# A change to a kernel

A Trainium2 kernel in raw Bass. Each change is traced through the code before it is run; then its result is given, and at the end why.

## The inputs

From the reference program:

~~~python
D_MODEL = 1024
BATCH = 1
SEQ = 1024
DEPTH = 1
DEC_BATCH = 8
DEC_SEQ = 1
PAST_LEN = 8192
PAGE_SIZE = 128
MIX_WIDTH = D_MODEL
HEAD_DIM = 64
RWKV_WIDTH = MIX_WIDTH // 2
RWKV_HEADS = RWKV_WIDTH // HEAD_DIM
RWKV_DECAY_LORA = 64
RWKV_A_LORA = 64
RWKV_GATE_LORA = 128
RWKV_GN_EPS = 64e-5
SWA_WIDTH = MIX_WIDTH - RWKV_WIDTH
SWA_HEADS = SWA_WIDTH // HEAD_DIM
SWA_KV_HEADS = 2
SWA_GROUP = SWA_HEADS // SWA_KV_HEADS
WINDOW = 128
ROPE_THETA = 10000.0
ATTN_SCALE = HEAD_DIM ** -0.5
D_FF = 2816
CONV_WIDTH = 3
NORM_EPS = 1e-6
MASK_VALUE = -1e30
RWKV_SIZES = (RWKV_WIDTH, RWKV_WIDTH, RWKV_WIDTH, RWKV_DECAY_LORA, RWKV_A_LORA, RWKV_GATE_LORA)
RWKV_COLS = sum(RWKV_SIZES)
SWA_SIZES = (SWA_WIDTH, SWA_KV_HEADS * HEAD_DIM, SWA_KV_HEADS * HEAD_DIM)
PROJ_COLS = RWKV_COLS + sum(SWA_SIZES)
kernel_name = 'hymba_rwkv7_swa_sink_convffn_step'
~~~

The reference program's inputs, by name, type and shape:

~~~text
x_prompt: float32 [1, 1024, 1024]
x_sample: float32 [8, 1, 1024]
state_rwkv_wkv: float32 [1, 8, 8, 64, 64]
state_rwkv_shift: float32 [1, 8, 1792]
cache_swa_k: float32 [1, 8, 128, 2, 64]
cache_swa_v: float32 [1, 8, 128, 2, 64]
state_ffn_conv: float32 [1, 8, 2, 5632]
c_prompt: float32 [1, 1024]
c_sample: float32 [8, 1024]
w_ada: float32 [1, 1024, 6144]
b_ada: float32 [1, 6144]
norm_pre_mix: float32 [1, 1024]
norm_post_mix: float32 [1, 1024]
norm_pre_ffn: float32 [1, 1024]
norm_post_ffn: float32 [1, 1024]
w_in: float32 [1, 1024, 2560]
rwkv_mu: float32 [1, 1792]
rwkv_w0: float32 [1, 512]
rwkv_w_up: float32 [1, 64, 512]
rwkv_a0: float32 [1, 512]
rwkv_a_up: float32 [1, 64, 512]
rwkv_g_up: float32 [1, 128, 512]
rwkv_k_k: float32 [1, 512]
rwkv_k_a: float32 [1, 512]
rwkv_r_k: float32 [1, 8, 64]
rwkv_ln_w: float32 [1, 512]
rwkv_ln_b: float32 [1, 512]
swa_sinks: float32 [1, 8]
w_out: float32 [1, 1024, 1024]
ffn_w_up: float32 [1, 1024, 5632]
ffn_conv_w: float32 [1, 3, 5632]
ffn_conv_b: float32 [1, 5632]
ffn_w_down: float32 [1, 2816, 1024]
~~~

## The kernel

This version passes the check below. Parts that the changes do not touch are left out, as marked.

~~~python
from contextlib import ExitStack
import numpy as np
import concourse.bass as bass
from concourse import mybir
F32 = mybir.dt.float32
F32R = mybir.dt.float32r
U32 = mybir.dt.uint32
BF16 = mybir.dt.bfloat16
ALU = mybir.AluOpType
ACT = mybir.ActivationFunctionType
AX = mybir.AxisListType
P = 128
D = 1024
KD = D // P
T = 1024
NS = 8
N = T + NS
# ... lines 18 to 24 left out
FC = FF // P
CW = 3
C = 64
NCH = T // C
NT = T // P
PW = N + 2
PO = 2
# ... lines 32 to 37 left out
BLK = 16
# ... lines 39 to 47 left out
def columns(table):
    at, n = {}, 0
    for name, width in table:
        at[name] = (n, n + width)
# ... lines 52 to 54 left out
PARAM_AT, PARAM_N = columns(PARAMS)
def build_program(nc, io):
    ctx = ExitStack()
    with ctx:
# ... lines 59 to 82 left out
        (PT,), REM = place([("PT", [P, PC, PW], F32)], PT0)
# ... lines 84 to 88 left out
        (S4, PR, VA, Kf, Vf, KTs, kvrow, sS, sP, sPT, mx, nm, sk, den, rd), at = place([
            ("S4", [P, 4, 4, 2 * P], F32), ("PR", [P, 2, 4, 2, P], F32),
            ("VA", [P, NT, P], F32), ("Kf", [P, NS, P], F32), ("Vf", [P, NS, P], F32), ("KTs", [P, NS, P], F32),
            ("kvrow", [NS, 2, P], F32), ("sS", [P, 64], F32), ("sP", [64, P], F32), ("sPT", [P, 64], F32),
            ("mx", [P, 4, 4], F32), ("nm", [P, 4, 4], F32), ("sk", [P, 4, 4], F32), ("den", [P, 4, 4], F32),
            ("rd", [P, 4, 4], F32)], REM)
# ... lines 95 to 97 left out
        (VJ, EB, VI, BN, KN, vTm, LT, MkT, DA, dtmp), at = place([
            ("VJ", [P, 2, NCH, C], F32), ("EB", [P, N + 64], F32), ("VI", [P, 2, NCH, C], F32), ("BN", [P, 2, NCH, C], F32),
            ("KN", [P, 2, NCH, C], F32), ("vTm", [P, NCH, C], F32), ("LT", [P, NCH, C], F32), ("MkT", [P, NCH, C], F32),
            ("DA", [P, BLK, BLK], F32), ("dtmp", [P, 64], F32)], REM)
        assert at <= RING - 3 * 4 * T
        (UNI, KB, Dm, DT, MP), at = place([
            ("UNI", [P, 7, NCH, C], F32), ("KB", [P, NCH, C], F32), ("Dm", [P, NCH, C], F32), ("DT", [P, NCH, C], F32),
            ("MP", [P, NCH, C], F32)], RING - 3 * 4 * T)
        Aff, R, Alpha = (UNI[:, 0], UNI[:, 4]), (UNI[:, 1], UNI[:, 3]), UNI[:, 2]
        AFF_R, READS = (UNI[:, 0:2], UNI[:, 3:5]), (UNI[:, 1:3], UNI[:, 2:4])
        ST, ET = UNI[:, 5], UNI[:, 6]
        VJ, VI, BN, KN, vTm, LT, MkT, KB, Dm, DT, MP = (x[:] for x in (VJ, VI, BN, KN, vTm, LT, MkT, KB, Dm, DT, MP))
        bT, NbT = (BN[:, 0], BN[:, 1]), (BN[:, 1], BN[:, 0])
        kTm, NkT = (KN[:, 0], KN[:, 1]), (KN[:, 1], KN[:, 0])
        Bx, Beta = EB[:, 0:N], EB[:, 0:T].rearrange("p (u c) -> p u c", c=C)
# ... lines 113 to 115 left out
        (TE, DW, SMP), at = place([("TE", [P, BLK, 32], F32), ("DW", [P, BLK, BLK], F32),
            ("SMP", [P, NJ, 6, NS], F32)], FB)
        keep = nc.alloc_sbuf_tensor_at("keep", [P, T], BF16, offset=base + at)
        (V6, V32, Osm, sa), at = place([
            ("V6", [P, 6, HD], F32), ("V32", [P, 32], F32), ("Osm", [P, 32], F32), ("sa", [P, 32], F32)], at)
# ... lines 121 to 124 left out
        F4, F3 = PT[:, 18, PO:PW], PT[:, 19, PO:PW]
# ... lines 126 to 145 left out
        ps = ctx.enter_context(nc.psum_tensor("ps", [P, 8, 512], F32))
# ... lines 147 to 165 left out
        ones, ident, bones = const("ones"), const("ident"), const("headsum")
        dve_step, act_step = sem("dve_step"), sem("act_step")
# ... lines 168 to 171 left out
        sq_ready, sumsq_ready, std_ready = sem("sq_ready"), sem("sumsq_ready"), sem("std_ready")
        sq_used = sem("sq_used")
        h_ready, h_hi, h_lo = sem("h_ready"), sem("h_hi"), sem("h_lo")
        w_hi, w_lo = sem("w_hi"), sem("w_lo")
        proj_ready, proj_out = sem("proj_ready"), sem("proj_out")
# ... lines 177 to 209 stand in the diff
            if j == 0:
                pieces = [x for x in pieces if x[0] not in of_chain]
            if j == NJ - 1:
                out, n = [], 0
                for x in pieces:
# ... lines 215 to 221 stand in the diff
                        out.append(x)
                assert n == SAMPLE_STEPS - 1
                pieces = out
            return pieces
        def half_count(j, half):
            return 2 * j + half + 1
        SIGNALS = {
            "unit_mm": {"values": ["p_values"], "p1a": ["p1a_mm"], "p1b": ["p1b_mm"], "p0": ["p0_mm"], "p2a": ["p2a_mm"],
                        "p2b": ["p2b_mm"], "W1": ["W1_mm"], "X": ["X_mm"], "J1": ["J1_mm"], "J2": ["J2_mm"], "J3": ["J3_mm"],
                        "Q": ["Q_mm"], "EO": ["EO_mm"], "AR": ["AR_mm"]},
            "unit_act": {"values": ["v_tokens"], "low": ["diag_out"], "p1b": ["bt_out"], "p0": ["at_out"], "p2b": ["kt_out"],
                         "W1": ["w1_out"], "spread": ["d_ready", "dt_ready"], "X": ["x_out"], "Q": ["q_out"],
                         "EO": ["e_out", "o_part"]},
            "unit_dve": {"low": ["md_out", "low_out"], "nbt": ["nbt_out"], "mnk": ["mkt_out", "nkt_out"],
# ... lines 236 to 242 stand in the diff
        COUNTS, HOME = {}, {}
        for group, told in SIGNALS.items():
            total = 0
            for j in range(-1, NJ + 1):
                for piece, x in order(j):
# ... lines 248 to 251 left out
        def signal(name):
            return s(HOME[name])
        def nth(name, count):
            return s(HOME[name]), COUNTS[name][count - 1]
# ... lines 256 to 267 left out
        def _(sp):
            def dma(dst, src, signal):
                return nc.sync.dma_start(dst, src).then_inc(signal, 16)
# ... lines 271 to 389 left out
        def _(pe):
# ... lines 391 to 468 left out
            def values(i):
# ... lines 470 to 498 left out
            def sample_attention(n):
# ... lines 500 to 513 left out
                elif n == 2:
                    pe.wait_ge(s("s_copied"), 1)
                    nc.tensor.transpose(ps[0:64, 0, 0:P], sS[:], ident).then_inc(s("s_turns"), 1)
                elif n == 3:
                    pe.wait_ge(s("s_probs"), 1)
                    nc.tensor.transpose(ps[:, 2, 0:64], sP[:], ident[0:64, 0:64]).then_inc(s("s_turns"), 1)
# ... lines 520 to 525 left out
                                                  start=True, stop=True)
                    mm.then_inc(s("s_valued"), 1)
                    pe.wait_ge(s("s_mixed"), 1)
            def by_head_sum(bank, src):
                for t in range(3):
# ... lines 531 to 549 stand in the diff
                    if j == 0:
                        pe.wait_ge(s("tanh_w"), 1)
                        pe.wait_ge(s("mixed"), NT)
                    else:
                        pe.wait_ge(*nth("v_tokens", j))
                    for t in range(3):
                        mm = nc.tensor.matmul(ps[:, 4 + t, 0:SL], lora[0:64, j * P:(j + 1) * P],
                                              PT[0:64, 12, PO + t * SL:PO + (t + 1) * SL], start=True, stop=True)
                    mm.then_inc(signal("p_decay"), 1)
                elif piece == "rate":
                    pe.wait_ge(*nth("sig_decay", j + 1))
                    for t in range(3):
                        mm = nc.tensor.matmul(ps[:, 4 + t, 0:SL], lora[64:P, j * P:(j + 1) * P],
                                              PT[64:P, 12, PO + t * SL:PO + (t + 1) * SL], start=True, stop=True)
                    mm.then_inc(signal("p_rate"), 1)
                elif piece == "norm":
                    pe.wait_ge(*nth("sig_rate", j + 1))
                    pe.wait_ge(*nth("k_square", j + 1))
                    by_head_sum(4, F3).then_inc(signal("p_norm"), 1)
                elif piece == "bonus":
                    pe.wait_ge(*nth("k_floor", j + 1))
                    pe.wait_ge(*nth("rkk", j + 1))
# ... lines 572 to 581 stand in the diff
                elif piece == "turn_sample":
                    pe.wait_ge(*nth("v_tokens", NJ))
                    pe.wait_ge(s("smp_ready"), NJ)
                    pe.wait_ge(*nth("exps", NJ))
                    for x in range(NJ):
                        mm = nc.tensor.transpose(ps[0:48, 6, x * P:(x + 1) * P], SMP[:, x].rearrange("p q b -> p (q b)"),
                                                 ident)
                    mm.then_inc(s("smp_turns"), 1)
                elif piece == "p1a":
                    if first:
                        pe.wait_ge(*nth("alpha", j + 1))
                        pe.wait_ge(*nth("beta", j + 1))
                        pe.wait_ge(*nth("ends_ready", j + 1))
                        if j >= 1:
# ... lines 596 to 658 stand in the diff
                    if j >= 1:
                        pe.wait_ge(s("o_done"), 2 * j)
                elif c == 1:
# ... lines 662 to 668 stand in the diff
                mm.then_inc(s("state_mm"), 1)
            def outer(j, half):
                if half == 0:
                    pe.wait_ge(s("state_ready"), NCH * (j + 1))
                else:
                    pe.wait_ge(s("o_done"), 2 * j + 1)
                for c in range(max(1, 8 * half), 8 * half + 8):
                    for h in HEADS:
                        mm = nc.tensor.matmul(ps[h, 7, c % 8 * C:c % 8 * C + C], ST[h, c - 1], R[j % 2][h, c],
                                              start=True, stop=True)
                mm.then_inc(s("outer_mm"), 1)
            for j in range(-1, NJ + 1):
                for piece, x in order(j):
                    if piece == "sample":
                        sample_attention(x)
                    elif piece == "chain":
                        chain(j - 1, x)
# ... lines 686 to 701 left out
            def gn_mean(j, bank):
                by_head_sum(bank, PT[:, 8 + j, PO:PW]).then_inc(s("gn_mean"), 1)
            def gn_var(j, bank):
                pe.wait_ge(s("gn_square"), j + 1)
                by_head_sum(bank, XG[j]).then_inc(s("gn_var"), 1)
# ... lines 707 to 834 left out
        def _(act):
# ... lines 836 to 840 left out
            def inverse_root(dst, src, bias, scale):
                link(nc.scalar.activation(dst, src, ACT.Ln, bias=bias, scale=scale))
                return nc.scalar.activation(dst, dst, ACT.Exp, scale=-0.5)
# ... lines 844 to 886 left out
            for n in range(2):
                act.wait_ge(s("v_turns"), n + 1)
                nc.scalar.activation(VA[:, 4 * n:4 * n + 4, :], ps[:, 6 + n, :].rearrange("p (i c) -> p i c", c=P),
                                     ACT.Copy).then_inc(s("v_turned"), 1)
            act.wait_ge(s("kvrow_turned"), 1)
            nc.scalar.activation(kvrow[:], ps[0:NS, 6, 0:2 * P].rearrange("p (i c) -> p i c", c=P),
                                 ACT.Copy).then_inc(s("kvrow_ready"), 1)
            def exps(u):
# ... lines 895 to 900 left out
                nc.scalar.activation(sk[:, u % 4, :], sk[:, u % 4, :], ACT.Exp).then_inc(s("exped"), 1)
            def move(u):
# ... lines 903 to 907 left out
                nc.scalar.activation(PR[:, u % 2, :, kt, :],
                                     ps[:, 4:6, :].rearrange("p b (j k c) -> p (b j) k c", k=2, c=P)[:, :, kt, :],
                                     ACT.Copy).then_inc(s("probs_turned"), 1)
            def mixed_out(i):
                act.wait_ge(s("valued"), i + 1)
                nc.scalar.activation(PT[:, 14:18, PO + i * P:PO + (i + 1) * P],
                                     ps[:, 6, :].rearrange("p (j c) -> p j c", c=P),
                                     ACT.Copy).then_inc(s("mixed"), 1)
# ... lines 916 to 926 left out
            def sample_attention(n):
                if n == 0:
                    act.wait_ge(s("sk_turns"), 1)
                    nc.scalar.activation(KTs[:], ps[:, 0:2, :].rearrange("p b (i c) -> p (b i) c", c=P),
                                         ACT.Copy).then_inc(s("sk_turned"), 1)
                elif n == 1:
                    act.wait_ge(s("s_scored"), 1)
                    nc.scalar.activation(sS[:].rearrange("p (b v g) -> p v b g", v=2, g=4),
                                         ps[:, 2:4, 0:32].rearrange("p v (b g) -> p v b g", g=4), ACT.Copy).then_inc(s("s_copied"), 1)
                elif n == 2:
                    act.wait_ge(s("s_maxed"), 1)
                    nc.scalar.activation(sP[:], sP[:], ACT.Exp, bias=nm[0:64, 0, 0:1], accum_out=den[0:64, 0, 0:1])
                    nc.scalar.activation(sk[0:64, 0, 0:1], sk[0:64, 0, 0:1], ACT.Exp).then_inc(s("s_exped"), 1)
                elif n == 3:
                    act.wait_ge(s("s_turns"), 2)
                    nc.scalar.activation(sPT[:], ps[:, 2, 0:64], ACT.Copy).then_inc(s("s_turned"), 1)
                elif n == 4:
                    act.wait_ge(s("s_valued"), 1)
                    nc.scalar.activation(PT[:, 14:18, PO + T:PW], ps[:, 1, 0:32].rearrange("p (b j) -> p j b", j=4),
                                         ACT.Copy).then_inc(s("s_mixed"), 1)
            def piece_of(piece, j, x):
                half = x // 2 if piece in QUARTERS else x
                par, n = j % 2, half_count(j, half)
                u = slice(8 * half, 8 * half + 8)
                side = const("side")
                if piece == "decay":
                    act.wait_ge(*nth("p_decay", j + 1))
                    if j >= 1:
                        act.wait_ge(*nth("exps", j))
                    nc.scalar.activation(slices(F0[:]), ps[:, 4:7, 0:SL], ACT.Sigmoid, bias=param("rwkv_w0", j)
                                         ).then_inc(signal("sig_decay"), 1)
                elif piece == "rate":
                    act.wait_ge(*nth("p_rate", j + 1))
                    if j >= 1:
                        act.wait_ge(*nth("beta", j))
                        act.wait_ge(*nth("alpha", j))
# ... lines 963 to 966 left out
                    nc.scalar.activation(slices(F1[:]), ps[:, 4:7, 0:SL], ACT.Sigmoid, bias=param("rwkv_a0", j)
                                         ).then_inc(signal("sig_rate"), 1)
                    nc.scalar.activation(F3, PT[:, 4 + j, PO:PW], ACT.Square, scale=param("rwkv_k_k", j)
                                         ).then_inc(signal("k_square"), 1)
                    act.wait_ge(*nth("sig_rate", j + 1))
                    nc.scalar.activation(F4, F1[:], ACT.Identity, bias=sc_mod[:, j:j + 1], scale=param("rwkv_k_a", j)
                                         ).then_inc(signal("k_rate"), 1)
                elif piece == "norm":
# ... lines 975 to 981 stand in the diff
                    if j >= 2:
                        act.wait_ge(s("outer_mm"), 2 * j - 2)
                    nc.scalar.activation(R[par].rearrange("p u c -> p (u c)"), F0[:, 0:T], ACT.Exp, scale=-KAPPA)
                    nc.scalar.activation(Bx[:, 0:T], F0[:, 0:T], ACT.Exp, scale=KAPPA)
                    nc.scalar.activation(SMP[:, j, 1, :], F0[:, T:N], ACT.Exp, scale=-KAPPA).then_inc(signal("exps"), 1)
                elif piece == "values":
# ... lines 988 to 995 stand in the diff
                elif piece == "low":
                    act.wait_ge(*nth("p1a_mm", n))
# ... lines 998 to 1015 stand in the diff
                        act.wait_ge(*nth(turned, j + 1))
                        nc.scalar.activation(dst[:, :, 0:32], src, ACT.Identity, scale=side[:, 0:1])
                        nc.scalar.activation(dst[:, :, 32:C], src, ACT.Identity, scale=side[:, 1:2]
# ... lines 1019 to 1025 stand in the diff
                                         ).then_inc(signal("q_out"), 1)
                elif piece == "EO":
                    act.wait_ge(*nth("EO_mm", n))
                    if j >= 1:
# ... lines 1030 to 1037 stand in the diff
                        sample_attention(x)
                    elif piece not in ("chain", "outer", "solve") and tells(piece, x):
                        piece_of(piece, j + 1 if piece in PREP else j, x)
            act.wait_ge(s("or_turns"), 1)
            nc.scalar.activation(PT[:, 8:12, PO + T:PW], ps[:, 5, 0:4 * NS].rearrange("p (j b) -> p j b", b=NS),
                                 ACT.Copy).then_inc(s("o_sample"), 1)
            def gn_square(j):
                act.wait_ge(s("centred"), j + 1)
                nc.scalar.activation(XG[j], PT[:, j, PO:PW], ACT.Square).then_inc(s("gn_square"), 1)
            def gn_log(j):
                act.wait_ge(s("gn_var"), j + 1)
                nc.scalar.activation(slices(XG[j]), ps[:, 0:3, 0:SL], ACT.Ln, bias=eps[:, 1:2], scale=1.0 / HD
                                     ).then_inc(s("gn_log"), 1)
            def gn_std(j):
                act.wait_ge(s("gn_log"), j + 1)
                nc.scalar.activation(XG[j], XG[j], ACT.Exp, scale=-0.5).then_inc(s("gn_std"), 1)
            def mix_hi(k, row, signal):
                nc.scalar.activation(XS[:, k, 0], PT[:, row, PO:PW], ACT.Copy).then_inc(s(signal), 1)
# ... lines 1056 to 1082 left out
            for n in range(KD):
# ... lines 1084 to 1089 left out
                nc.scalar.activation(slices(MO[:, n]), three(n % 2), ACT.Copy).then_inc(s("out_out"), 1)
            act.wait_ge(s("sq_total"), 1)
            inverse_root(slices(rsC[:]), three(0), eps[:, 0:1], 1.0 / D).then_inc(s("std2"), 1)
# ... lines 1093 to 1097 left out
            def w3(m_slot, in_count, used):
# ... lines 1099 to 1101 left out
                nc.scalar.activation(spl3[:, m_slot, 0], raw3[:, m_slot], ACT.Copy).then_inc(s("w3_hi"), 1)
# ... lines 1103 to 1105 left out
            inverse_root(slices(rsC[:]), three(1), eps[:, 0:1], 1.0 / D).then_inc(s("std2"), 1)
            for k in range(KD):
                act.wait_ge(s("h2_ready"), k + 1)
                nc.scalar.activation(XS[:, k, 0], MO[:, k], ACT.Copy).then_inc(s("h2_hi"), 1)
            def evac_up(c, chunk, job, bank_set, before):
# ... lines 1111 to 1115 left out
                nc.scalar.activation(slices(Z[:, c]), three(bank_set), ACT.Identity, bias=col(b, chunk),
                                     scale=col(a, chunk)).then_inc(s("up_out"), 1)
            def gate_up(pair, slot):
# ... lines 1119 to 1121 left out
                nc.scalar.activation(act2[:, slot, 0], G[:], ACT.Copy).then_inc(s("g_hi"), 1)
# ... lines 1123 to 1154 left out
            for t in range(3):
# ... lines 1156 to 1160 left out
                nc.scalar.activation(Z[:, 1, THIRDS[t]], ps[:, 3 + t, 0:SL], ACT.Identity,
                                     bias=col(PARAM_AT["ffn_conv_b"][0], 2 * FC - 1),
                                     scale=col(PARAM_AT["ffn_conv_w"][0] + 2 * 2 * FC, 2 * FC - 1)).then_inc(s("third_out"), 1)
# ... lines 1164 to 1181 left out
        def _(pool):
# ... lines 1183 to 1189 left out
            def small_copies(j):
                pool.wait_ge(*nth("kf", j + 1))
                pool.wait_ge(*nth("kk", j + 1))
                for n, src in ((0, F3), (2, F4), (3, F1), (4, PT[:, j, PO:PW]), (5, PT[:, 8 + j, PO:PW])):
                    ins = nc.gpsimd.tensor_copy(SMP[:, j, n, :], src[:, T:N])
# ... lines 1195 to 1201 left out
            def solve(j, part):
# ... lines 1203 to 1232 left out
            def scale(dst, src, by):
# ... lines 1234 to 1256 left out
        def _(dve):
# ... lines 1258 to 1286 left out
            for k in range(KD):
                ins = nc.vector.tensor_tensor(xT[:, k], xT[:, k], rs[:], ALU.mult)
# ... lines 1289 to 1297 left out
            def low(k):
# ... lines 1299 to 1383 left out
            nc.vector.tensor_scalar(sc_mod[:], params("rwkv_k_a"), -1.0, 1.0, ALU.mult, ALU.add).then_inc(s("sc_ready"), 1)
# ... lines 1385 to 1405 left out
            def piece_of(piece, j, x):
                half = x // 2 if piece in QUARTERS else x
                par, n = j % 2, half_count(j, half)
                r, k, v = (PT[:, c + j, PO:PW] for c in (0, 4, 8))
                u = slice(8 * half, 8 * half + 8)
                side, half_of = const("side"), const("half")
                if piece == "scan":
                    dve.wait_ge(*nth("sig_decay", j + 1))
                    if j == 0:
                        dve.wait_ge(s("sets"), 2)
                    nc.vector.tensor_tensor_scan(F0[:, 0:T], keep[:], F0[:, 0:T], 0.0, ALU.mult, ALU.add
                                                 ).then_inc(signal("scan"), 1)
                elif piece == "kf":
                    dve.wait_ge(*nth("k_rate", j + 1))
                    nc.vector.tensor_tensor(F4, F4, k, ALU.mult).then_inc(signal("kf"), 1)
                elif piece == "rkk":
                    dve.wait_ge(*nth("kf", j + 1))
                    if j == 0:
                        dve.wait_ge(s("mixed"), NT)
                    else:
                        dve.wait_ge(*nth("p1b_mm", 2 * j))
                    nc.vector.scalar_tensor_tensor(Bx, r, param("rwkv_r_k", j), F4, ALU.mult, ALU.mult
                                                   ).then_inc(signal("rkk"), 1)
                elif piece == "kk":
                    dve.wait_ge(*nth("k_norm", j + 1))
                    dve.wait_ge(*nth("k_rate", j + 1))
                    link(nc.vector.scalar_tensor_tensor(F3, k, param("rwkv_k_k", j), F3, ALU.mult, ALU.mult))
                    nc.vector.tensor_tensor(F1[:], F1[:], F3, ALU.mult).then_inc(signal("kk"), 1)
                elif piece == "bonus":
                    dve.wait_ge(*nth("p_bonus", j + 1))
                    nc.vector.tensor_tensor(slices(k), ps[:, 4:7, 0:SL], slices(v), ALU.mult).then_inc(signal("bonus"), 1)
                elif piece == "alpha":
                    dve.wait_ge(*nth("exps", j + 1))
                    if j >= 1:
                        dve.wait_ge(*nth("p2a_mm", 2 * j))
                    nc.vector.scalar_tensor_tensor(Alpha[:, :, 1:C], unit(F3)[:, :, 1:C], -1.0, R[par][:, :, 0:C - 1],
                                                   ALU.mult, ALU.mult)
                    nc.vector.tensor_scalar(Alpha[:, :, 0:1], unit(F3)[:, :, 0:1], -1.0, None, ALU.mult
                                            ).then_inc(signal("alpha"), 1)
# ... lines 1445 to 1451 stand in the diff
                    nc.vector.tensor_tensor(Beta, unit(F1), Beta, ALU.mult).then_inc(signal("beta"), 1)
                elif piece == "ends":
                    dve.wait_ge(*nth("alpha", j + 1))
                    dve.wait_ge(s("aff"), j + 1)
                    nc.vector.tensor_tensor(R[par], unit(r), R[par], ALU.mult).then_inc(signal("ends_ready"), 1)
                elif piece == "low":
# ... lines 1458 to 1460 left out
                    reads = two_wide(half)[:, :, 1 - par]
                    nc.vector.scalar_tensor_tensor(MdA[:, u], reads[:, :, 32:C], side[:, 1:2], MdA[:, u], ALU.mult, ALU.add
                                                   ).then_inc(signal("md_out"), 1)
                    nc.vector.tensor_tensor(LT[:, u], reads, all8(const("beyond")), ALU.mult).then_inc(signal("low_out"), 1)
                elif piece == "nbt":
                    nc.vector.tensor_tensor(NbT[par][:, u], two_wide(half)[:, :, par], all8(const("upto")), ALU.mult
                                            ).then_inc(signal("nbt_out"), 1)
                elif piece == "mnk":
                    dve.wait_ge(*nth("p2a_mm", n))
                    nc.vector.tensor_tensor(MkT[:, u], two_wide(half)[:, :, 1 - par], all8(const("after")), ALU.mult
                                            ).then_inc(signal("mkt_out"), 1)
                    nc.vector.tensor_tensor(NkT[par][:, u], two_wide(half)[:, :, par], all8(const("upto")), ALU.mult
                                            ).then_inc(signal("nkt_out"), 1)
# ... lines 1474 to 1487 left out
                elif piece == "spread":
                    done = D_STEPS - 4
                    for md, src, told in ((MdA, DW[:].rearrange("p r x -> p x r"), "d_turned"), (MdB, DW[:], "dt_turned")):
# ... lines 1491 to 1494 left out
                            nc.vector.tensor_scalar(TE[:, :, z * BLK:(z + 1) * BLK], src, half_of[:, z:z + 1], None, ALU.mult
                                                    ).then_inc(s("d_step"), 1)
                        done += 2
                        d_wait(j, done)
                        nc.vector.transpose(md.rearrange("p c (z y) -> p y z c", z=2), TE[:].rearrange("p q r -> p (q r)")
# ... lines 1500 to 1511 stand in the diff
                    dve.wait_ge(s("states_out"), 16 * j)
                nc.vector.tensor_copy(ST[:, c], ps[:, 7, 0:C]).then_inc(s("state_ready"), 1)
            def outer(j, half):
                first = C if half == 0 else 0
                dve.wait_ge(s("outer_mm"), half_count(j, half))
                dve.wait_ge(*nth("o_part", half_count(j, half)))
                o = PT[:, 8 + j, PO + 512 * half + first:PO + 512 * half + 512]
                nc.vector.tensor_tensor(o, ps[:, 7, first:512], o, ALU.add).then_inc(s("o_done"), 1)
# ... lines 1520 to 1523 left out
            def sample(n):
# ... lines 1525 to 1541 left out
                elif n == 8:
                    nc.vector.tensor_reduce(Osm[:], sTmp, AX.X, ALU.add).then_inc(s("sample_o"), 1)
# ... lines 1544 to 1557 left out
            def centre(j):
                dve.wait_ge(s("gn_mean"), j + 1)
                nc.vector.scalar_tensor_tensor(slices(PT[:, j, PO:PW]), three(min(j, 1)), -1.0 / HD,
                                               slices(PT[:, 8 + j, PO:PW]), ALU.mult, ALU.add).then_inc(s("centred"), 1)
# ... lines 1562 to 1772 left out
def _consts():
# ... lines 1774 to 1789 left out
    low = np.arange(BLK)[:, None] > np.arange(BLK)[None, :]
# ... lines 1791 to 1793 left out
    half = HD // 2
# ... lines 1795 to 1874 left out
~~~

## The check

Each version is built for the chip and then run in the instruction-level simulator with its race detector on. The run must end, and the outputs must be finite and agree with the reference within bounds. A version can fail by a data race, a semaphore race, a deadlock, NaN or inf, wrong values, a read of memory that it has not written, or a refusal by the build. The simulator fills memory that was never written with NaN and refuses most reads of bytes that still belong to an earlier tile.

## Change 1, to the kernel above

~~~diff
--- before.py
+++ after.py
@@ -177,33 +177,37 @@
         S = {}
         def two_wide(half):
             return ps[:, 2 * half:2 * half + 2, :].rearrange("p b (c x s) -> p (b c) x s", x=2, s=C)
-        def one_wide(bank):
-            return ps[:, bank, :].rearrange("p (c s) -> p c s", s=C)
+        def narrow(half, side):
+            return ps[:, 2 * half:2 * half + 2, 256 * side:256 * side + 256].rearrange("p z (u s) -> p z u s", s=C)
+        def by_parity(x):
+            return x.rearrange("p (z u) c -> p z u c", z=2)
+        def place_of(c):
+            return 8 * (c // 8) + 4 * (c % 2) + c % 8 // 2
+        def bank_of(c):
+            return 2 * (c // 8) + c % 2
         HEADS = (slice(0, HD), slice(HD, P))
         SAMPLE_STEPS = 9
-        PREP = ("decay", "rate", "norm", "kf", "rkk", "kk", "bonus", "scan", "exps", "alpha", "kappa", "beta",
+        PREP = ("decay", "rate", "norm", "root", "kf", "rkk", "kk", "bonus", "scan", "exps", "alpha", "kappa", "beta",
                 "ends")
         QUARTERS = ("p1a", "p2a", "Q", "EO", "AR")
-        ONCE = ("values", "p2b", "W1")
+        ONCE = ("values",)
         def tells(piece, x):
             return x % 2 == 1 if piece in QUARTERS + ONCE else True
         def order(j):
             if j < 0:
-                return [("decay", 0), ("sample", 0), ("rate", 0), ("sample", 1), ("norm", 0), ("sample", 2), ("kf", 0),
+                return [("decay", 0), ("sample", 0), ("rate", 0), ("sample", 1), ("norm", 0), ("root", 0), ("sample", 2), ("kf", 0),
                         ("rkk", 0), ("sample", 3), ("kk", 0), ("bonus", 0), ("sample", 4), ("scan", 0), ("exps", 0),
                         ("alpha", 0), ("kappa", 0), ("beta", 0), ("ends", 0)]
-            def quarters(name):
-                return [(name, x) for x in range(4)]
-            pieces = [("p1a", 0), ("chain", 0), ("p1a", 1), ("chain", 1), ("p1a", 2), ("low", 0), ("chain", 2), ("p1a", 3),
-                      ("chain", 3), ("nbt", 0), ("values", 0), ("chain", 4), ("low", 1), ("values", 1), ("turn", 0),
-                      ("chain", 5), ("p1b", 0), ("turn", 1), ("solve", 0), ("chain", 6), ("p0", 0), ("nbt", 1), ("chain", 7),
-                      ("p1b", 1), ("chain", 8), ("p0", 1), ("decay", 0), ("chain", 9), ("p2a", 0), ("chain", 10),
-                      ("p2a", 1), ("rate", 0), ("chain", 11), ("p2a", 2), ("mnk", 0), ("chain", 12), ("p2a", 3), ("chain", 13),
-                      ("kf", 0), ("norm", 0), ("chain", 14), ("p2b", 0), ("mnk", 1), ("chain", 15), ("p2b", 1), ("outer", 0),
-                      ("W1", 0), ("W1", 1), ("spread", 0), ("outer", 1), ("rkk", 0), ("scan", 0), ("X", 0), ("X", 1),
-                      ("J1", 0), ("J1", 1), ("kk", 0), ("bonus", 0), ("J2", 0), ("J2", 1), ("J3", 0), ("J3", 1), ("exps", 0),
-                      ("Q", 0), ("Q", 1), ("alpha", 0), ("Q", 2), ("Q", 3), ("kappa", 0), ("beta", 0)]
-            pieces += quarters("EO") + [("ends", 0)] + quarters("AR")
+            pieces = [("p1a", 0), ("p1a", 1), ("p1a", 2), ("low", 0), ("p1a", 3), ("chain", 0), ("nbt", 0), ("values", 0),
+                      ("low", 1), ("turn", 0), ("values", 1), ("chain", 1), ("turn", 1), ("solve", 0), ("p1b", 0), ("p0", 0),
+                      ("chain", 2), ("nbt", 1), ("p1b", 1), ("p0", 1), ("chain", 3), ("decay", 0), ("chain", 4), ("p2a", 0),
+                      ("p2a", 1), ("chain", 5), ("mnk", 0), ("p2a", 2), ("p2a", 3), ("chain", 6), ("rate", 0), ("chain", 7),
+                      ("mnk", 1), ("p2b", 0), ("p2b", 1), ("chain", 8), ("scan", 0), ("W1", 0), ("W1", 1), ("chain", 9),
+                      ("kf", 0), ("spread", 0), ("norm", 0), ("chain", 10), ("X", 0), ("chain", 11), ("X", 1), ("chain", 12),
+                      ("rkk", 0), ("J1", 0), ("chain", 13), ("J1", 1), ("chain", 14), ("J2", 0), ("chain", 15), ("J2", 1),
+                      ("outer", 0), ("bonus", 0), ("J3", 0), ("J3", 1), ("outer", 1), ("root", 0), ("Q", 0), ("Q", 1),
+                      ("kk", 0), ("exps", 0), ("Q", 2), ("Q", 3), ("alpha", 0), ("kappa", 0), ("EO", 0), ("EO", 1), ("EO", 2),
+                      ("beta", 0), ("EO", 3), ("ends", 0), ("AR", 0), ("AR", 1), ("AR", 2), ("AR", 3)]
             of_chain = ("chain", "outer")
             if j == NJ:
                 return [x for x in pieces if x[0] in of_chain]
@@ -215,7 +219,7 @@
                     if x == ("chain", 7):
                         out.append(("turn_sample", 0))
                     if x[0] in PREP:
-                        if x[0] not in ("decay", "rate", "scan", "bonus", "norm"):
+                        if x[0] not in ("decay", "rate", "scan", "bonus", "norm", "root"):
                             out.append(("update", n))
                             n += 1
                     else:
@@ -236,7 +240,7 @@
                          "spread": ["d_turned", "dt_turned"], "J1": ["j1_out"], "J2": ["j2_out"], "J3": ["j3_out"],
                          "AR": ["ar_out"]},
             "prep_mm": {"decay": ["p_decay"], "rate": ["p_rate"], "norm": ["p_norm"], "bonus": ["p_bonus"]},
-            "prep_act": {"decay": ["sig_decay"], "rate": ["sig_rate", "k_square", "k_rate"], "norm": ["k_floor", "k_norm"],
+            "prep_act": {"decay": ["sig_decay"], "rate": ["sig_rate", "k_square", "k_rate"], "norm": ["k_floor", "k_log"], "root": ["k_norm"],
                          "exps": ["exps"]},
             "prep_dve": {"scan": ["scan"], "kf": ["kf"], "rkk": ["rkk"], "kk": ["kk"], "bonus": ["bonus"],
                          "alpha": ["alpha"], "kappa": ["kappa"], "beta": ["beta"], "ends": ["ends_ready"]}}
@@ -531,19 +535,21 @@
                     mm = nc.tensor.matmul(ps[:, bank + t, 0:SL], bones, src[:, t * SL:(t + 1) * SL],
                                           start=True, stop=True)
                 return mm
+            def at_place(x):
+                return lambda h, c: x[h, place_of(c)]
             def piece_of(piece, j, x):
                 half = x // 2 if piece in QUARTERS else x
                 first = x % 2 == 0 or piece not in QUARTERS
                 par, n = j % 2, half_count(j, half)
-                def unit_product(first_bank, stationary, moving):
-                    per = 4 if piece in QUARTERS else 8
-                    for c in range(per * x, per * x + per):
-                        for h in HEADS:
-                            m = moving(h, c)
+                chunks = range(4 * x, 4 * x + 4) if piece in QUARTERS else range(8 * x, 8 * x + 8)
+                def unit_product(side, stationary, moving, crossed):
+                    for c in chunks:
+                        for g in range(2):
+                            m = moving(HEADS[g], c)
                             w = m.shape[1] * (m.shape[2] if len(m.shape) == 3 else 1)
-                            at = c % per * w
-                            mm = nc.tensor.matmul(ps[h, first_bank + c % 8 // per, at:at + w], stationary[h, c], m,
-                                                  start=True, stop=True)
+                            at = 256 * side + c % 8 // 2 * w
+                            mm = nc.tensor.matmul(ps[HEADS[g ^ (crossed and c % 2)], bank_of(c), at:at + w],
+                                                  stationary(HEADS[g], c), m, start=True, stop=True)
                     if tells(piece, x):
                         mm.then_inc(signal(piece + "_mm"), 1)
                 if piece == "decay":
@@ -572,10 +578,10 @@
                     by_head_sum(4, Bx).then_inc(signal("p_bonus"), 1)
                 elif piece == "values":
                     pe.wait_ge(*nth("bonus", j + 1))
-                    for c in range(8 * x, 8 * x + 8):
-                        for h in HEADS:
-                            mm = nc.tensor.matmul(ps[h, 4 + c // 8, (c % 8) * C:(c % 8 + 1) * C],
-                                                  PT[h, 8 + j, PO + c * C:PO + (c + 1) * C], ident[h, h],
+                    for c in chunks:
+                        for g in range(2):
+                            mm = nc.tensor.matmul(ps[HEADS[g ^ c % 2], 4 + c % 2, c // 2 * C:c // 2 * C + C],
+                                                  PT[HEADS[g], 8 + j, PO + c * C:PO + (c + 1) * C], ident[HEADS[g], HEADS[g]],
                                                   start=True, stop=True)
                     if tells(piece, x):
                         mm.then_inc(signal("p_values"), 1)
@@ -596,63 +602,61 @@
                             pe.wait_ge(*nth("ar_out", n - 2))
                         else:
                             pe.wait_ge(s("s_mixed"), 1)
-                    unit_product(2 * half, Beta, lambda h, c: READS[par][h, :, c])
+                    unit_product(0, lambda h, c: Beta[h, c], lambda h, c: READS[par][h, :, c], 1)
                 elif piece == "p1b":
                     pe.wait_ge(s("aff"), j + 1)
                     pe.wait_ge(*nth("low_out", n))
                     pe.wait_ge(*nth("nbt_out", n))
-                    unit_product(2 * half, Beta, lambda h, c: Aff[par][h, c])
+                    unit_product(0, lambda h, c: Beta[h, c], lambda h, c: Aff[par][h, c], 1)
                 elif piece == "p0":
-                    unit_product(2 * half + 1, Alpha, lambda h, c: ident[h, h])
+                    unit_product(1, lambda h, c: Alpha[h, c], lambda h, c: ident[h, h], 1)
                 elif piece == "p2a":
                     if first:
                         pe.wait_ge(*nth("kappa", j + 1))
                         pe.wait_ge(*nth("bt_out", n))
                         pe.wait_ge(*nth("at_out", n))
-                    unit_product(2 * half, KB, lambda h, c: READS[par][h, :, c])
+                    unit_product(0, lambda h, c: KB[h, c], lambda h, c: READS[par][h, :, c], 1)
                 elif piece == "p2b":
-                    pe.wait_ge(*nth("nkt_out", 2 * j + 1))
-                    unit_product(half, KB, lambda h, c: Aff[par][h, c])
+                    pe.wait_ge(*nth("nkt_out", n))
+                    unit_product(0, lambda h, c: KB[h, c], lambda h, c: Aff[par][h, c], 1)
                 elif piece == "W1":
-                    pe.wait_ge(*nth("nkt_out", 2 * j + 2))
+                    pe.wait_ge(*nth("kt_out", n))
                     pe.wait_ge(*nth("v_tokens", j + 1))
-                    unit_product(2 + half, MkT, lambda h, c: vTm[h, c])
+                    unit_product(1, at_place(MkT), at_place(vTm), 0)
                 elif piece == "X":
-                    pe.wait_ge(*nth("kt_out", j + 1))
+                    pe.wait_ge(*nth("w1_out", n))
                     pe.wait_ge(*nth("d_ready", j + 1))
-                    unit_product(half, LT, lambda h, c: Dm[h, c])
+                    unit_product(0, at_place(LT), at_place(Dm), 0)
                 elif piece == "J1":
-                    pe.wait_ge(*nth("w1_out", j + 1))
                     pe.wait_ge(*nth("dt_ready", j + 1))
                     pe.wait_ge(*nth("x_out", n))
-                    unit_product(2 + half, MP, lambda h, c: DT[h, c])
+                    unit_product(1, at_place(MP), at_place(DT), 0)
                 elif piece == "J2":
                     pe.wait_ge(*nth("j1_out", n))
-                    unit_product(half, MP, lambda h, c: LT[h, c])
+                    unit_product(0, at_place(MP), at_place(LT), 0)
                 elif piece == "J3":
                     pe.wait_ge(*nth("j2_out", n))
-                    unit_product(2 + half, MP, lambda h, c: MkT[h, c])
+                    unit_product(1, at_place(MP), at_place(MkT), 0)
                 elif piece == "Q":
                     if first:
-                        pe.wait_ge(*nth("j2_out", 2 * j + 2))
                         pe.wait_ge(*nth("j3_out", n))
-                    unit_product(2 * half, LT, lambda h, c: VI[h, :, c])
+                    unit_product(0, at_place(LT), lambda h, c: VI[h, :, place_of(c)], 0)
                 elif piece == "EO":
                     if first:
                         pe.wait_ge(*nth("q_out", n))
-                    for c in range(4 * x, 4 * x + 4):
-                        out = slice(c % 4 * P, c % 4 * P + P)
-                        for h in HEADS:
-                            nc.tensor.matmul(ps[h, 2 * half + c % 8 // 4, out], VJ[h, 1, c], BN[h, :, c], start=True, stop=False)
-                        for h in HEADS:
-                            mm = nc.tensor.matmul(ps[h, 2 * half + c % 8 // 4, out], vTm[h, c], KN[h, :, c],
-                                                  start=False, stop=True)
+                    for first_c in chunks[::2]:
+                        for term, (stat, mov) in enumerate(((VJ[:, 1], BN), (vTm, KN))):
+                            for c in (first_c, first_c + 1):
+                                for g in range(2):
+                                    mm = nc.tensor.matmul(ps[HEADS[g ^ c % 2], bank_of(c), c % 8 // 2 * P:c % 8 // 2 * P + P],
+                                                          stat[HEADS[g], place_of(c)], mov[HEADS[g], :, place_of(c)],
+                                                          start=(term == 0), stop=(term == 1))
                     if tells(piece, x):
                         mm.then_inc(signal("EO_mm"), 1)
                 elif piece == "AR":
                     if first:
                         pe.wait_ge(*nth("o_part", n))
-                    unit_product(2 * half, VJ[:, 0], lambda h, c: BN[h, :, c])
+                    unit_product(0, at_place(VJ[:, 0]), lambda h, c: BN[h, :, place_of(c)], 1)
             def chain(j, c):
                 if c == 0:
                     pe.wait_ge(*nth("e_out", 2 * j + 2))
@@ -662,7 +666,7 @@
                     pe.wait_ge(*nth("ar_out", 2 * j + 2))
                 pe.wait_ge(s("state_ready"), NCH * j + c)
                 for h in HEADS:
-                    mm = nc.tensor.matmul(ps[h, 7, 0:C], ET[h, c], ident[h, h], start=True, stop=(c == 0))
+                    mm = nc.tensor.matmul(ps[h, 7, 0:C], ET[h, place_of(c)], ident[h, h], start=True, stop=(c == 0))
                 if c >= 1:
                     for h in HEADS:
                         mm = nc.tensor.matmul(ps[h, 7, 0:C], Aff[j % 2][h, c], ST[h, c - 1], start=False, stop=True)
@@ -975,7 +979,10 @@
                     act.wait_ge(*nth("p_norm", j + 1))
                     nc.scalar.activation(slices(F3), ps[:, 4:7, 0:SL], ACT.Relu, bias=eps[:, 3:4]).then_inc(signal("k_floor"), 1)
                     act.wait_ge(*nth("k_floor", j + 1))
-                    inverse_root(F3, F3, eps[:, 2:3], 1.0).then_inc(signal("k_norm"), 1)
+                    nc.scalar.activation(F3, F3, ACT.Ln, bias=eps[:, 2:3], scale=1.0).then_inc(signal("k_log"), 1)
+                elif piece == "root":
+                    act.wait_ge(*nth("k_log", j + 1))
+                    nc.scalar.activation(F3, F3, ACT.Exp, scale=-0.5).then_inc(signal("k_norm"), 1)
                 elif piece == "exps":
                     act.wait_ge(*nth("scan", j + 1))
                     act.wait_ge(*nth("p_bonus", j + 1))
@@ -988,8 +995,8 @@
                     act.wait_ge(*nth("p_values", j + 1))
                     if j >= 1:
                         act.wait_ge(*nth("EO_mm", 2 * j))
-                    nc.scalar.activation(vTm, ps[:, 4:6, :].rearrange("p b (i c) -> p (b i) c", c=C),
-                                         ACT.Copy).then_inc(signal("v_tokens"), 1)
+                    nc.scalar.activation(vTm.rearrange("p (e z u) c -> p z e (u c)", e=2, z=2),
+                                         ps[:, 4:6, :].rearrange("p z (e x) -> p z e x", e=2), ACT.Copy).then_inc(signal("v_tokens"), 1)
                 elif piece == "turn_sample":
                     act.wait_ge(s("smp_turns"), 1)
                     nc.scalar.activation(SM48, ps[0:48, 6, :], ACT.Copy).then_inc(s("sm48_ready"), 1)
@@ -998,18 +1005,18 @@
                     nc.scalar.activation(MdA[:, u], two_wide(half)[:, :, 1 - par, 0:32], ACT.Identity, scale=side[:, 0:1]
                                          ).then_inc(signal("diag_out"), 1)
                 elif piece == "p1b":
-                    act.wait_ge(*nth("p1b_mm", n))
-                    nc.scalar.activation(bT[par][:, u], one_wide(2 * half), ACT.Copy).then_inc(signal("bt_out"), 1)
+                    act.wait_ge(*nth("p0_mm", n))
+                    nc.scalar.activation(by_parity(bT[par][:, u]), narrow(half, 0), ACT.Copy).then_inc(signal("bt_out"), 1)
                 elif piece == "p0":
                     act.wait_ge(*nth("p0_mm", n))
-                    nc.scalar.activation(VI[:, 0, u], one_wide(2 * half + 1), ACT.Copy).then_inc(signal("at_out"), 1)
+                    nc.scalar.activation(by_parity(VI[:, 0, u]), narrow(half, 1), ACT.Copy).then_inc(signal("at_out"), 1)
                 elif piece == "p2b":
-                    act.wait_ge(*nth("p2b_mm", j + 1))
-                    nc.scalar.activation(kTm[par], ps[:, 0:2, :].rearrange("p b (c s) -> p (b c) s", s=C), ACT.Copy
+                    act.wait_ge(*nth("p2b_mm", n))
+                    nc.scalar.activation(by_parity(kTm[par][:, u]), narrow(half, 0), ACT.Copy
                                          ).then_inc(signal("kt_out"), 1)
                 elif piece == "W1":
-                    act.wait_ge(*nth("W1_mm", j + 1))
-                    nc.scalar.activation(VI[:, 1], ps[:, 2:4, :].rearrange("p b (c s) -> p (b c) s", s=C), ACT.Copy
+                    act.wait_ge(*nth("W1_mm", n))
+                    nc.scalar.activation(by_parity(VI[:, 1, u]), narrow(half, 1), ACT.Copy
                                          ).then_inc(signal("w1_out"), 1)
                 elif piece == "spread":
                     for dst, src, turned, told in ((Dm, MdA, "d_turned", "d_ready"), (DT, MdB, "dt_turned", "dt_ready")):
@@ -1019,7 +1026,7 @@
                                              ).then_inc(signal(told), 1)
                 elif piece == "X":
                     act.wait_ge(*nth("X_mm", n))
-                    nc.scalar.activation(MP[:, u], one_wide(half), ACT.Copy).then_inc(signal("x_out"), 1)
+                    nc.scalar.activation(by_parity(MP[:, u]), narrow(half, 0), ACT.Copy).then_inc(signal("x_out"), 1)
                 elif piece == "Q":
                     act.wait_ge(*nth("Q_mm", n))
                     nc.scalar.activation(VJ[:, :, u].rearrange("p x u c -> p u x c"), two_wide(half), ACT.Copy
@@ -1030,8 +1037,8 @@
                         act.wait_ge(s("state_mm"), NCH * j)
                     out = two_wide(half)
                     nc.scalar.activation(ET[:, u], out[:, :, par], ACT.Copy).then_inc(signal("e_out"), 1)
-                    o = PT[:, 8 + j, PO + half * 512:PO + half * 512 + 512].rearrange("p (u c) -> p u c", c=C)
-                    nc.scalar.activation(o, out[:, :, 1 - par], ACT.Copy).then_inc(signal("o_part"), 1)
+                    o = PT[:, 8 + j, PO + half * 512:PO + half * 512 + 512].rearrange("p (u z c) -> p z u c", z=2, c=C)
+                    nc.scalar.activation(o, by_parity(out[:, :, 1 - par]), ACT.Copy).then_inc(signal("o_part"), 1)
             for j in range(-1, NJ + 1):
                 for piece, x in order(j):
                     if piece == "sample":
@@ -1445,7 +1452,7 @@
                 elif piece == "kappa":
                     dve.wait_ge(*nth("exps", j + 1))
                     if j >= 1:
-                        dve.wait_ge(*nth("p2b_mm", j))
+                        dve.wait_ge(*nth("p2b_mm", 2 * j))
                     nc.vector.tensor_tensor(KB, unit(F4), Beta, ALU.mult).then_inc(signal("kappa"), 1)
                 elif piece == "beta":
                     dve.wait_ge(*nth("kappa", j + 1))
@@ -1500,12 +1507,15 @@
                                             ).then_inc(signal(told), 1)
                 elif piece in ("J1", "J2", "J3"):
                     dve.wait_ge(*nth(piece + "_mm", n))
-                    nc.vector.tensor_tensor((MkT if piece == "J2" else LT)[:, u], one_wide(half + (0 if piece == "J2" else 2)),
-                                            DT[:, u], ALU.add).then_inc(signal(piece.lower() + "_out"), 1)
+                    nc.vector.tensor_tensor(by_parity((MkT if piece == "J2" else LT)[:, u]), narrow(half, int(piece != "J2")),
+                                            by_parity(DT[:, u]), ALU.add).then_inc(signal(piece.lower() + "_out"), 1)
                 elif piece == "AR":
                     dve.wait_ge(*nth("AR_mm", n))
-                    dst = AFF_R[par][:, :, u].rearrange("p x u c -> p u x c")
-                    nc.vector.tensor_tensor(dst, two_wide(half), dst, ALU.add).then_inc(signal("ar_out"), 1)
+                    for z in range(2):
+                        dst = AFF_R[par][:, :, 8 * half + z:8 * half + 8:2].rearrange("p x u c -> p u x c")
+                        ins = nc.vector.tensor_tensor(dst, ps[:, 2 * half + z, :].rearrange("p (u x s) -> p u x s", x=2, s=C), dst,
+                                                      ALU.add)
+                    ins.then_inc(signal("ar_out"), 1)
             def chain(j, c):
                 dve.wait_ge(s("state_mm"), j * NCH + c + 1)
                 if c == 0 and j >= 1:
~~~

### Trace

1. Hunks in order.
 - Helpers: `one_wide` gives way to `narrow`, `by_parity`, `place_of` and `bank_of` (banks 0-3). "root" joins PREP, ONCE keeps only "values", and the order list is rewritten.
 - The last-unit filter excludes "root"; "norm" signals `k_floor`, `k_log`, and "root" signals `k_norm`.
 - PE: chunk c goes to bank `2*(c//8)+c%2`, with partition halves crossed for odd c in some products. Waits change in p2b, W1, X, J1, Q. EO, AR and chain are re-indexed.
 - ACT: Ln and Exp are split; evacuations of vTm, bT, VI, kTm, MP and o are reshaped.
 - DVE: kappa's count, the J outputs, and AR in two instructions.

2. Layout. c=0 gives bank 0, place 0; c=1 gives bank 1, place 4; c=7 gives bank 1, place 7; c=8 gives bank 2, place 8; c=15 gives bank 3, place 15. `two_wide` enumerates 4z+u inside a half, which equals `place_of`. `narrow` reads columns 256*side+64u of bank 2*half+z, matching `at`. For width 128, u=3 ends at column 512, inside the bank.

3. Head crossing. Values for odd c put head g on half 1-g, and so do p1a, p1b, p0, p2a and p2b. W1, X, J1, J2, J3 and Q multiply operands that are crossed alike and stay uncrossed. EO and AR cross back, so ET, o, Aff and R have natural heads. `chain` reads ET at `place_of(c)` and Aff at c, and AR's slice `8*half+z:8*half+8:2` is the natural order. vTm's (e z u) against bank z, column 256e+64u also agrees. The mapping holds.

4. Do two row tiles meet in one bank and quadrant? For even c, row g writes half g of the even bank; for odd c, row g writes half 1-g of the odd bank. Crossed and uncrossed pieces follow each other only behind waits: W1 waits `kt_out` and EO waits `q_out`. In EO, bank z sees start, then accumulation on the same columns, before the next start there. The PSUM page of the Trainium skill says `first_mm` clears a whole bank by quadrant; no other group is open there. Closed.

5. PSUM reuse. p1b and p0 now share banks, so ACT's p1b waits `p0_mm`, n. p2a waits both outputs. p2b waits `nkt_out`, n, W1 waits `kt_out`, X waits `w1_out`, J1 `x_out`, J2 `j1_out`, J3 `j2_out`, Q `j3_out`. For half 0 these touch banks 0,1 only; for half 1, banks 2,3. Dropping Q's wait for `j2_out` of 2j+2 is harmless, because J2 of half 1 no longer touches bank 1.

6. Counts. p2b and W1 tell twice per unit, so n = 2j+1, 2j+2 fits, and kappa's `nth("p2b_mm", 2*j)` covers both halves of all earlier units. In the last unit kf, rkk, kk, exps, alpha, kappa, beta, ends give n=8, equal to `SAMPLE_STEPS - 1`. `turn_sample` at chain 7 follows ("values", 1). Chain 15 precedes outer 0, and outer 1 precedes exps. No printed wait but ACT's p1b wait for `p0_mm` points forward in the new order, and PE's p0 has no wait of its own. The pool's loop is left out.

7. Scan has moved ahead of kk, so does alpha still find F3 written? kk's first instruction is wrapped in `link`, as are the other dependent same-engine steps, and its second instruction reads F3. Alpha then reads an F3 whose completion that link has covered. Beta waits `kappa`, issued after kk's F1 write. Closed.

8. The list now has `("outer", 0), ("bonus", 0), ("J3", 0), ("J3", 1), ("outer", 1), ("root", 0), ("Q", 0), ("Q", 1), ("kk", 0)`. Before, kk came first and bonus directly after it. On DVE, `k` is `PT[:, 4 + j, PO:PW]`. Bonus writes `nc.vector.tensor_tensor(slices(k), ps[:, 4:7, 0:SL], slices(v), ALU.mult)`, replacing k over all columns. kk reads it: `scalar_tensor_tensor(F3, k, param("rwkv_k_k", j), F3, ...)`. Does another line keep the old k? rkk uses r and F4, kf reads k earlier, and k_square reads `PT[:, 4 + j]` earlier on ACT. None saves k for kk.

9. Trips. At j=-1 the order is still kk, then bonus, so prepared unit 0 is right. At j=0, bonus for unit 1 writes PT row 5 and kk for unit 1 then reads row 5. The same happens with row 6 at j=1 and row 7 at j=2. At j=NJ-1 bonus is dropped and kk becomes an update. So three of four head pairs get a removal key built from bonus times v, divided by the norm of the true k.

10. Is the new write-then-read on DVE ordered by a semaphore? kk waits `k_norm` and `k_rate`, both from ACT. Root waits `k_log`, which goes back to `k_floor` and `p_norm`, all before bonus. Bonus increments `bonus`, and the only printed waiter is PE's "values" in the next unit.

11. A transitive path through the DVE pieces in between? J3 waits `J3_mm`, and PE's J3 waits `j2_out`, a DVE increment from before bonus. Outer 1 waits `outer_mm`; PE's outer 1 waits `o_done` of outer 0, also before bonus. ACT's root takes nothing from PE's later pieces. PE's Q waits `j3_out`, which follows bonus, but kk does not wait for Q. No path leads from bonus completing to kk starting.

12. Does queue order suffice? The Vector engine page of the Trainium skill says the DRAIN does not make a same-engine read-after-write safe, although a measured intervening op removed the stale read. Here J3 stands between, so silicon would probably read the new k. By semaphores the pair is still unordered, and the kernel's own `link` between kk's two instructions is the kind of edge missing here. The old pair was read-then-write, with kk's reading instruction wrapped in `link`, a different case.

13. Weighing. Layout, banks, counts and legality close. One fault stands: bonus overwrites k before kk reads it, for units 1 to 3 on every schedule. It shows first as an unordered write and read of PT rows 5 to 7, which a race detector should report during the run. If distance on one queue were accepted as order, the run would end with wrong and probably finite outputs. The forecast is a data race, with wrong values as the close alternative.

Verdict before the run: it fails with a data race (chance of passing: 4 in 100).

### Result

The version failed with a data race.

~~~text
RaceCondition: Single-core race (core 0)
READ(PT_64) without proper synchronization with prior op WRITE(PT_64) which is DVE instruction #318, but this READ is only synchronized with DVE instructions through #317.
Prior Instruction I-9489 : DVE TensorTensor wait:S[prep_mm]>=8 out=[dt.float32@PT_64_set+5172:[[20680, 128], [1, 1032]]] in=[dt.float32@ps_set+2048:[[4096, 128], [512, 3], [1, 344]], dt.float32@PT_64_set+9308:[[20680, 128], [1, 1032]]] op=AluOpType.mult  update:S[prep_dve]++1
Current Instruction I-9496 : DVE TensorScalarPtr wait:S[prep_act]>=12 out=[dt.float32@PT_64_set+19648:[[20680, 128], [1, 1032]]] in=[dt.float32@PT_64_set+5172:[[20680, 128], [1, 1032]], dt.float32@par_51_set+103:[[307, 128], [1, 1]], dt.float32@PT_64_set+19648:[[20680, 128], [1, 1032]]] op0=AluOpType.mult reverse0=False op1=AluOpType.mult reverse1=False apply_transpose=False is_tensor_scalar_addr=False is_scalar_tensor_tensor=True is_tensor_tensor_scan=False negate_second_output=False  update:S[dve_step]++1
~~~

## Trying a fix

Steps 8 to 11 found this fault. The WRITE is I-9489, unit 1's bonus product into PT row 5 (5172 = 5*1034+2); the READ is I-9496, the first kk instruction. kk waits prep_act>=12, which covers DVE only through #317, one short of bonus at #318.

~~~diff
--- before.py
+++ after.py
@@ -206,6 +206,6 @@
                       ("kf", 0), ("spread", 0), ("norm", 0), ("chain", 10), ("X", 0), ("chain", 11), ("X", 1), ("chain", 12),
                       ("rkk", 0), ("J1", 0), ("chain", 13), ("J1", 1), ("chain", 14), ("J2", 0), ("chain", 15), ("J2", 1),
-                      ("outer", 0), ("bonus", 0), ("J3", 0), ("J3", 1), ("outer", 1), ("root", 0), ("Q", 0), ("Q", 1),
-                      ("kk", 0), ("exps", 0), ("Q", 2), ("Q", 3), ("alpha", 0), ("kappa", 0), ("EO", 0), ("EO", 1), ("EO", 2),
+                      ("outer", 0), ("J3", 0), ("J3", 1), ("outer", 1), ("root", 0), ("Q", 0), ("Q", 1),
+                      ("kk", 0), ("bonus", 0), ("exps", 0), ("Q", 2), ("Q", 3), ("alpha", 0), ("kappa", 0), ("EO", 0), ("EO", 1), ("EO", 2),
                       ("beta", 0), ("EO", 3), ("ends", 0), ("AR", 0), ("AR", 1), ("AR", 2), ("AR", 3)]
             of_chain = ("chain", "outer")
~~~

With bonus directly after kk, kk reads the true k and bonus then overwrites it, as at j=-1 and in the passing kernel. PE's bonus still precedes ACT's exps, which waits p_bonus, and values waits bonus, so neither wait points forward. COUNTS follow order, and the last unit still has eight updates. The remaining risk is a fault in EO, AR, the chain or the sample steps that the early stop hid. Chance of passing: 83 in 100.

The patched version passed the check.

The run confirms that restoring kk before bonus cures the fault: kk reads the true k, and no wait was added; the version was not run on a chip. The rest of the new order stays, but bonus no longer stands ahead of J3. The cause credits `prep_act>=12` with the cover through #317; 12 is only `k_rate`. At j=0 the list drops chain and outer, so the piece before bonus on DVE is J2 of half 1, and its cover comes through DVE's J3 of half 1: `J3_mm`, then PE's wait for `j2_out`.

## Why change 1 failed

The rule is that bonus overwrites k in place, so each reader of the old k has to come earlier. Before the change the order list protected these lines, with `("kk", 0), ("bonus", 0)` and kk's read of k wrapped in `link`. A wait for `bonus` in kk would have ordered the pair and left kk reading the product. A chip would be harmed: units 1 to 3 get a k that is overwritten, wholly or in part (not run).

The trace in hindsight. The forecast was right. Steps 8 to 12 decided it: the swap found in step 8, the trip at j=0 with row 5, and the missing path from bonus to kk. The message confirms row 5 and that the checker does not take DVE queue order as completion, which settles the doubt in step 13 between a race and wrong values as the first report. Step 7 opens with a false premise: "Scan has moved ahead of kk". The old list already had `("rkk", 0), ("scan", 0)` before `("kk", 0)`; scan moved ahead of kf, norm and rkk, and the conclusion of the step does not depend on it. Its clause that the other dependent same-engine steps are wrapped in `link` is too wide: rkk waits for `kf` by its count. Step 6 left the pool's loop unchecked and step 7 rested on the body of `link`, neither of which is printed. The patched version passed with the layout, banks and counts of the change untouched, which agrees with steps 2 to 6.

To carry over. When a list that fixes issue order is rewritten, check for each piece that overwrites a value in place that every other reader of the old value still comes earlier and is ordered before the write, and that any new write-then-read on VectorE has a completion wait or an explicit drain, since the Vector engine page says the DRAIN after every op does not make it safe.
